# A change to a kernel

A Trainium2 kernel in raw Bass. Each change is traced through the code before it is run; then its result is given, and at the end why.

## The inputs

From the reference program:

~~~python
D_MODEL = 1024
BATCH = 1
SEQ = 128
DEPTH = 1
DEC_BATCH = 1
DEC_SEQ = 128
PAST_LEN = 128
GRID_W = 64
EPS = 1e-6
SSM_WIDTH = D_MODEL // 2
SSM_GROUP = 16
SSM_GROUPS = SSM_WIDTH // SSM_GROUP
SSM_STATE = 64
MLA_HEADS = 8
QK_NOPE = 64
QK_ROPE = 32
V_DIM = 64
Q_RANK = 384
KV_RANK = 256
MLA_WIDTH = MLA_HEADS * V_DIM
MIX_WIDTH = SSM_WIDTH + MLA_WIDTH
IN_WIDTH = SSM_WIDTH + Q_RANK + KV_RANK + QK_ROPE
IN_SPLITS = (SSM_WIDTH, SSM_WIDTH + Q_RANK, SSM_WIDTH + Q_RANK + KV_RANK)
ROPE_BASE = 10000.0
Q_BLOCK = 128
N_KEYS = 128
N_EXPERTS = N_KEYS * N_KEYS
PEER_HEADS = 8
PEER_TOPK = 16
KEY_DIM = 128
TOKEN_BLOCK = 128
kernel_name = "hymba_s5_mla_peer_prefix_dit"
F32 = jnp.float32
~~~

The reference program's inputs, by name, type and shape:

~~~text
x_prompt: float32 [1, 128, 1024]
x_sample: float32 [1, 128, 1024]
c: float32 [1, 1024]
cache_ckv: float32 [1, 1, 128, 256]
cache_krope: float32 [1, 1, 128, 32]
state_ssm: float32 [1, 1, 2, 2, 32, 64]
c_ctx: float32 [1024]
w_mod: float32 [1, 1024, 6144]
b_mod: float32 [1, 6144]
norm1: float32 [1, 1024]
w_in: float32 [1, 1024, 1184]
ssm_lam_re: float32 [1, 2, 32, 64]
ssm_lam_im: float32 [1, 2, 32, 64]
ssm_log_dt: float32 [1, 2, 32]
ssm_b_re: float32 [1, 2, 32, 64, 16]
ssm_b_im: float32 [1, 2, 32, 64, 16]
ssm_c_re: float32 [1, 2, 32, 16, 64]
ssm_c_im: float32 [1, 2, 32, 16, 64]
ssm_d: float32 [1, 512]
w_glu: float32 [1, 512, 512]
q_norm: float32 [1, 384]
w_uq: float32 [1, 384, 768]
kv_norm: float32 [1, 256]
w_uk: float32 [1, 256, 512]
w_uv: float32 [1, 256, 512]
w_out: float32 [1, 1024, 1024]
norm2: float32 [1, 1024]
w_query: float32 [1, 1024, 2048]
sub_keys: float32 [1, 8, 2, 128, 128]
u_table: float32 [1, 16384, 1024]
v_table: float32 [1, 16384, 1024]
final_norm: float32 [1024]
~~~

## The kernel

This version passes the check below. Parts that the changes do not touch are left out, as marked.

~~~python
import math
from contextlib import ExitStack
import numpy as np
import concourse.bass as bass
from concourse import mybir
F32 = mybir.dt.float32
U32 = mybir.dt.uint32
ALU = mybir.AluOpType
ACT = mybir.ActivationFunctionType
AX = mybir.AxisListType
P = 128
G = 2
D = 1024
KD = D // P
EPS = 1e-6
# ... lines 16 to 18 left out
DT = 2 * TILES
# ... lines 20 to 25 left out
QKV = QR + ROPE + KVR
# ... lines 27 to 29 left out
PH, TOPK, NKEYS = 8, 16, 128
HI = PH * 2
PICKS = PH * TOPK
BATCH = 4
NB = PICKS // BATCH
# ... lines 35 to 44 left out
LOW = -3.0e38
TWO_PI = 6.283185
LATE, LATE2, SPARE = 16, 17, 18
RING = 4096
PAGES = [(f"mod0.{k}", (0, 1, 2, 3, 4, 5, 0, 1)[k]) for k in range(8)]
# ... lines 50 to 56 stand in the diff
BY_TANH = [28, 29, 30, 31]
CUBE, ROOT = 0.044715, math.sqrt(2.0 / math.pi)
# ... lines 59 to 65 stand in the diff
    for pick in range(PICKS * G):
        if pick in arriving:
            queue.insert(0, (arriving[pick], None))
        page_, prior = queue.pop(0)
# ... lines 70 to 75 left out
        if pick not in ADDED and (page_ != 15 or pick >= 45):
# ... lines 77 to 83 left out
def bank_plan():
    order = [("mq0", 5), ("xT_0_0", 6), ("xT_0_1", 7), ("xT_1_0", 0), ("xT_1_1", 1), ("mcol", 4), ("W_0_0", 2), ("W_0_1", 3),
             ("W_1_0", 5), ("W_1_1", 4), ("u_0", 6), ("u_1", 7), ("u_2", 2), ("u_3", 3),
             ("W_2_0", 4), ("W_2_1", 5), ("cq_0", 6), ("kv_0", 7), ("W_3_0", 2), ("W_3_1", 3), ("mq1", 3), ("K", 4)]
    five = [1, 2, 6, 7, 0]
# ... lines 89 to 97 stand in the diff
             "row_g1_1_0", "row_g1_1_1", "qry_0_2", "h2T_1_0", "sc_0_2", "h2T_1_1", "back_1_0", "back_1_1",
             "qry_1_0", "sc_1_0", "qry_1_1", "sc_1_1", "qry_0_3", "sc_0_3", "qry_1_2", "sc_1_2", "qry_1_3", "sc_1_3",
             "row_g2_0_0", "row_g2_0_1", "row_g2_1_0", "row_g2_1_1"]
    order += [(n, four[i % 4]) for i, n in enumerate(names)]
    order += [(f"acc_{g}_{h}", 2 * g + h) for g in range(G) for h in range(2)]
    plan, uses = {}, [0] * 8
    for name, bank in order:
# ... lines 105 to 110 left out
def layer(nc, x_prompt, x_sample, consts_in, powers_in, w_mod01, w_mod2, b_mod, w_in_u, w_in_qkv, bmat, cmat,
# ... lines 112 to 115 left out
    ROW, ROW_BEFORE, ROW_USE = row_plan()
    with ExitStack() as ctx:
        def sb(name, shape, dt=F32):
            return ctx.enter_context(nc.sbuf_tensor(name, shape, dt))
        def sem(name):
            return ctx.enter_context(nc.semaphore(name))
# ... lines 122 to 128 left out
        mem = sb("mem", [P, MEM])
        late = sb("late", [P, 6176])
        yb = sb("yb", [P, 2048])
        spare_page = sb("spare_page", [P, PAGE])
        x = sb("x", [P, G, D])
        h = sb("h", [P, G, D])
        hT = sb("hT", [P, KD, G * P])
        mixT = hT
        modrow = sb("modrow", [P, 3, 512])
        brow = sb("brow", [P, 512])
        scol = sb("scol", [P, KD, 32])
        krope = sb("krope", [P, 3, ROPE])
        cqT1 = sb("cqT1", [P, QR])
        ones0 = sb("ones0", [P, 2 * SL])
# ... lines 143 to 149 stand in the diff
            cut[name] = consts[:, at:at + n]
            at += n
        ccol = cut["ccol"].rearrange("p (k g) -> p k g", k=KD)
# ... lines 153 to 159 left out
        def part(n):
            o[0] += n
            return small[:, o[0] - n:o[0]]
        msx, rstd = part(2), part(2)
        ms_a, rstd_a = part(4), part(4)
        ms_2, rstd_2 = part(2), part(2)
        ms_f, rstd_f = part(2), part(2)
        rad4 = part(DT)
        hlast = part(2 * DT)
        pair_sel = part(4)
        acol, bcol = part(G * KD).rearrange("p (g k) -> p g k", g=G), part(G * KD).rearrange("p (g k) -> p g k", g=G)
        mx, nb, rs, rr = part(8), part(8), part(8), part(8)
        dots, gel, wts = part(SLOTS), part(SLOTS), part(SLOTS)
        krt = part(2 * ROPE).rearrange("p (i a d) -> p i a d", i=2, a=1)
        ssum, rsum = part(2), part(2)
# ... lines 175 to 180 stand in the diff
            o[0] += n
            return mem[:, o[0] - n:o[0]]
        tops = part(64).rearrange("p (i n) -> p i n", i=4)
        topi = part(64).bitcast(U32).rearrange("p (i n) -> p i n", i=4)
        topf = part(64).rearrange("p (i n) -> p i n", i=4)
        best = part(UP).rearrange("p (a n) -> p a n", a=2)
        pos = part(UP).bitcast(U32).rearrange("p (a n) -> p a n", a=2)
        halves = part(2 * UP).bitcast(U32).rearrange("p (a r n) -> p a r n", a=2, r=2)
        halvesf, numbers = (part(2 * UP).rearrange("p (a r n) -> p a r n", a=2, r=2) for _ in range(2))
        def page(n):
            if n == SPARE:
# ... lines 192 to 219 left out
        qryT = yb[:, 0:512].rearrange("p (i n) -> p i n", i=4)
# ... lines 221 to 229 left out
        class Attention:
            def __init__(self, g):
# ... lines 232 to 236 left out
                turned = far if g else late
# ... lines 238 to 254 left out
        tmpB = [late[:, 1024:2048], yb[:, 512:1536]]
# ... lines 256 to 258 left out
        keys_sb = page(10).rearrange("p (i n) -> p i n", i=HI)
# ... lines 260 to 269 left out
        filled = [sem(f"bank{b}_filled") for b in range(8)]
        emptied = [sem(f"bank{b}_emptied") for b in range(8)]
        landed = {p: sem(f"page{p}_landed") for p in (0, 1, 2, 3, 4, 5, 6, 7, 8, 9, 13, 14, 15, LATE, LATE2)}
        uq_tail_in = sem("uq_tail_in")
        mod_used = sem("mod_used")
        consts_here, powers_in_, x_in, b_in, c_in, brow_in, late_in = (
            sem(n) for n in ("consts_here", "powers_here", "x_in", "b_in", "c_in", "brow_in", "late_in"))
        kvb_in, keys_in, fn_in, cache_in = (sem(n) for n in ("kvb_in", "keys_in", "fn_in", "cache_in"))
        act_step, dve_step, pool_step, pool_set = sem("act_step"), sem("dve_step"), sem("pool_step"), sem("pool_set")
        silu_ready, dt_ready, lrp_ready, mag_ready, arg_ready, sine_ready, coef_used = (
            sem(n) for n in ("silu_ready", "dt_ready", "lrp_ready", "mag_ready", "arg_ready", "sine_ready", "coef_used"))
        angle_ready, tab_ready, xpow_ready, x0_ready, lag0_ready, ypow_ready = (
            sem(n) for n in ("angle_ready", "tab_ready", "xpow_ready", "x0_ready", "lag0_ready", "ypow_ready"))
        sqx_ready, rstdx_ready, xn_ready = sem("sqx_ready"), sem("rstdx_ready"), sem("xn_ready")
        cols_ready = sem("cols_ready")
        sqa_ready, rstda_ready, latent_ready, ckv_ready, krope_ready = (
            sem(n) for n in ("sqa_ready", "rstda_ready", "latent_ready", "ckv_ready", "krope_ready"))
        rad4_ready, dec_ready, bu_ready, bu_used, prod_ready, v_ready, g_ready, qd_ready, qp_ready, last_ready = (
            sem(n) for n in ("rad4_ready", "dec_ready", "bu_ready", "bu_used", "prod_ready", "v_ready", "g_ready",
                             "qd_ready", "qp_ready", "last_ready"))
        sum_ready, out_used, cols2_ready, rootd_ready = (sem(n) for n in ("sum_ready", "out_used", "cols2_ready", "rootd_ready"))
        qkv_used, first_ready = sem("qkv_used"), sem("first_ready")
        ut_in, toep_in = ([sem(f"{n}_in{c}") for c in range(NC)] for n in ("ut", "toep"))
        y_ready, ysb_ready, ysh_ready, y_read, yg_ready, ygh_ready, ssm_ready = (
            sem(n) for n in ("y_ready", "ysb_ready", "ysh_ready", "y_read", "yg_ready", "ygh_ready", "ssm_ready"))
        q_ready, k_ready, nb_ready, exp_ready, rr_ready, probs_ready = (
            sem(n) for n in ("q_ready", "k_ready", "nb_ready", "exp_ready", "rr_ready", "probs_ready"))
        g1_ready, sq2_ready, rstd2_ready, h2_ready, g2_ready = (
            sem(n) for n in ("g1_ready", "sq2_ready", "rstd2_ready", "h2_ready", "g2_ready"))
        scores_ready, best_ready, gexp_ready, idx_ready, gates_ready = (
            sem(n) for n in ("scores_ready", "best_ready", "gexp_ready", "idx_ready", "gates_ready"))
        row_landed = {p: sem(f"row{p}_landed") for p in sorted(set(ROW))}
        dots_ready, gel_ready, wts_ready, diag_ready, row_free, row_added = (
# ... lines 303 to 308 stand in the diff
        def wait_filled(eng, name):
            b, n = plan[name]
            eng.wait_ge(filled[b], n)
# ... lines 312 to 316 left out
        def page_at(name):
            return PAGES[ORDER[name]][1]
# ... lines 319 to 326 left out
        MOD = [f"mod0.{k}" for k in range(8)] + [f"mod1.{k}" for k in range(8)] + [f"mod2{s}.{i}" for s in "ab" for i in range(4)]
        SRC = {f"mod{q}.{k}": w_mod01[q, k] for q in range(2) for k in range(KD)}
        SRC |= {f"mod2{s}.{i}": w_mod2["ab".index(s), i] for s in "ab" for i in range(4)}
# ... lines 330 to 334 left out
        LAST_USE = {"in_u.0": "u_3", "in_u.1": "u_3", "qkv.0": "kv_1", "qkv.1": "kv_1", "qkv.2": "kv_1", "uq": "q_1_1", "ukv": "v2", "glu": "glu1", "out0.1": "mix_1_0", "out1.1": "mix_1_1",
# ... lines 336 to 338 left out
        def _(sp):
            def wait_used(name):
                if name in MOD:
                    sp.wait_ge(mod_used, MOD.index(name) + 1)
                else:
                    wait_filled(sp, LAST_USE[name])
            def load(name):
                n, at_ = ORDER[name], page_at(name)
                prior = [p for p, where in PAGES[:n] if where == at_]
                if prior:
                    wait_used(prior[-1])
                src = SRC[name]
                sp.dma_start(page(at_)[:, 0:src.shape[1]], src).then_inc(landed[at_], 16)
# ... lines 352 to 380 left out
            for name in ("qkv.0", "qkv.1", "qkv.2", "mod1.0"):
                load(name)
# ... lines 383 to 385 left out
            load("uq")
            sp.dma_start(page(0)[:, 1344:1728], w_uq[:, 1920:2304]).then_inc(uq_tail_in, 16)
            load("ukv")
            inputs_to_chunks(3)
            for n in range(ORDER["mod1.1"], ORDER["mod1.4"]):
                load(PAGES[n][0])
            for c in range(NC):
                kernel_windows(c)
                load(f"mod1.{4 + c}")
            load("glu")
            load("out0.1")
            sp.wait_ge(last_ready, 2 * NC)
            load("mod2a.0")
            sp.wait_ge(y_ready, 2)
            load("out1.1")
            load("out0.0")
            sp.wait_ge(y_ready, NC)
            for n in range(ORDER["mod2a.1"], ORDER["mod2b.0"]):
                load(PAGES[n][0])
            sp.dma_start(page(10), keys).then_inc(keys_in, 16)
            wait_filled(sp, "at0")
# ... lines 407 to 417 stand in the diff
            sp.dma_start(fnb, final_norm.to_broadcast([P, D])).then_inc(fn_in, 16)
            for g, y in enumerate((y_prompt, y_sample)):
                sp.wait_ge(y_out_ready, g + 1)
# ... lines 421 to 425 left out
        def _(pe):
# ... lines 427 to 433 left out
            def arrived(name):
                at_ = page_at(name)
                pe.wait_ge(landed[at_], 16 * sum(where == at_ for _, where in PAGES[:ORDER[name] + 1]))
# ... lines 437 to 441 left out
            def quad_step(q, k):
# ... lines 443 to 449 left out
                if k < KD - 1:
                    mm.then_inc(mod_used, 1)
                else:
                    finish(mm, name)
                    wait_filled(pe, name)
                    pe.sem_inc(mod_used, 1)
# ... lines 456 to 461 left out
            def pair_step(s, i):
                name, j0 = f"mq2{s}", 2 * "ab".index(s)
                out = start(name) if i == 0 else bank(name)
                arrived(f"mod2{s}.{i}")
                w = weight(f"mod2{s}.{i}", 512, 4)
                if i == 3 and s == "b":
                    pair_bias(out, j0)
                for k in range(2):
                    for j in range(2):
                        at_ = 64 * k + 32 * j
                        mm = pe.matmul(out[at_:at_ + 32, :], scol[:, 2 * i + k, :], w[:, 2 * k + j, :],
                                       start=i == 0, stop=i == 3, tile_position=(0, at_))
                if i < 3:
                    mm.then_inc(mod_used, 1)
                else:
                    finish(mm, name)
                    wait_filled(pe, name)
                    pe.sem_inc(mod_used, 1)
                if i == 0 and s == "a":
                    pair_bias(out, j0)
# ... lines 482 to 575 left out
            def latents(g, ks):
                if ks[0] == 0:
                    start(f"cq_{g}")
                    start(f"kv_{g}")
                out, out2_ = bank(f"cq_{g}"), bank(f"kv_{g}")
                for k in ks:
                    arrived(f"qkv.{k // 3}")
                    w = page(page_at(f"qkv.{k // 3}"))[:, QKV * (k % 3):QKV * (k % 3) + QKV]
                    mm = pe.matmul(out[:, 0:QR + ROPE], hT[:, k, P * g:P * g + P], w[:, 0:QR + ROPE], start=k == 0, stop=k == KD - 1)
                    if k == KD - 1:
                        finish(mm, f"cq_{g}")
                    mm = pe.matmul(out2_[:, 0:KVR], hT[:, k, P * g:P * g + P], w[:, QR + ROPE:QKV], start=k == 0, stop=k == KD - 1)
                    if k == KD - 1:
                        finish(mm, f"kv_{g}")
                    elif g and k % 3 == 2:
                        mm.then_inc(qkv_used, 1)
# ... lines 592 to 659 left out
            def gate_projection(g, ks):
                arrived("glu")
                w, out = weight("glu", SSM, 4), bank(f"glu{g}") if ks[0] else start(f"glu{g}")
                for k in ks:
                    for c in range(NC):
                        mm = pe.matmul(out[:, P * c:P * c + P], w[:, k, P * c:P * c + P], yT[:, k, g, :],
                                       start=k == 0 and c == 0, stop=k == 3 and c == NC - 1)
                if ks[-1] == 3:
                    finish(mm, f"glu{g}")
            def out_projection(g, half, ks, first=False, last=False):
                name = f"mix_{g}_{half}"
                out = start(name) if first else bank(name)
                for i, k in enumerate(ks):
                    arrived(f"out{half}.{k // 4}")
                    mixed = ygh[:, 1, k, :] if g and k < 4 else mixT[:, k, P * g:P * g + P]
                    mm = pe.matmul(out, mixed, weight(f"out{half}.{k // 4}", 512, 4)[:, k % 4, :],
                                   start=first and i == 0, stop=last and i == len(ks) - 1)
                if last:
                    finish(mm, name)
                elif g and ks[-1] == 3:
                    mm.then_inc(out_used, 1)
            def columns_turned():
                wait_emptied(pe, "mq1")
                transposes("mcs", [modrow[:, 1, P * q:P * q + P] for q in range(4)])
                wait_emptied(pe, "mq2a")
# ... lines 685 to 692 left out
            def turned_back(g, q):
                wait_emptied(pe, f"h2T_{g}_{q}")
                transposes(f"back_{g}_{q}", [hT[:, k, P * g:P * g + P] for k in range(4 * q, 4 * q + 4)])
# ... lines 696 to 710 left out
            def first_queries():
                name = "qry_0_0a"
                out = start(name)
                for q in range(2):
                    wait_emptied(pe, f"h2T_0_{q}")
                    arrived(f"query0.{q}")
                    w = weight(f"query0.{q}", 512, 4)
                    for i in range(2):
                        for k in range(4):
                            mm = pe.matmul(out[:, P * i:P * i + P], w[:, k, P * i:P * i + P], hT[:, 4 * q + k, 0:P],
                                           start=q == 0 and i == 0 and k == 0, stop=q == 1 and i == 1 and k == 3)
                finish(mm, name)
            def second_queries():
# ... lines 724 to 741 stand in the diff
                    for half in range(2):
                        start(f"acc_{g}_{half}")
                pe.wait_ge(diag_ready, summed_rank(pick))
                for half in range(2):
                    mm = pe.matmul(bank(f"acc_{g}_{half}"), diag[:, pick % DEEP, :],
                                   row_of(pick)[:, D + 512 * half:D + 512 * half + 512], start=first, stop=last)
                    if last:
                        finish(mm, f"acc_{g}_{half}")
                if not last:
                    mm.then_inc(row_free, 1)
                elif g == 0:
                    wait_filled(pe, "acc_0_1")
                    pe.sem_inc(row_free, 1)
# ... lines 755 to 814 left out
            pair_step("a", 0)
# ... lines 816 to 821 left out
            gate_projection(0, (0, 1))
            attended(0)
            gate_projection(0, (2, 3))
            pair_step("a", 1)
# ... lines 826 to 854 stand in the diff
                if pick == 3:
                    latents_turned(1)
                elif pick in (4, 5):
# ... lines 858 to 916 left out
                elif pick in (104, 105, 106, 107):
                    if pick == 104:
                        wait_emptied(pe, "mq2b")
# ... lines 920 to 923 left out
        def _(act):
            n = [0]
            def step(ins):
                n[0] += 1
                ins.then_inc(act_step, 1)
                act.wait_ge(act_step, n[0])
            def evacuate(dst, src, name):
                wait_filled(act, name)
                empties(act.copy(dst, src), name)
            def decays(u):
                act.wait_ge(g_ready, 2 * (u - 1))
                for a in range(8):
                    act.activation(dec[:, u % 2, a, :], ones0[:, :], ACT.Copy, scale=rad4[:, 8 * u + a:8 * u + a + 1]).then_inc(dec_ready, 1)
# ... lines 937 to 954 left out
            def latent_squares(g):
                for i, (name, width) in enumerate(((f"cq_{g}", QR), (f"kv_{g}", KVR))):
                    wait_filled(act, name)
                    act.activation(att[g].cqn[:, 0:width] if i == 0 else att[g].ckvn[:, g, :], bank(name)[:, 0:width], ACT.Square,
                                   accum_out=ms_a[:, 2 * g + i:2 * g + i + 1]).then_inc(sqa_ready, 1)
                act.copy(krope[:, 2 * g, :], bank(f"cq_{g}")[:, QR:QR + ROPE]).then_inc(krope_ready, 1)
            def latents_scaled(g):
# ... lines 962 to 966 left out
                empties(act.activation(a.ckvn[:, g, :], bank(f"kv_{g}")[:, 0:KVR], ACT.Copy,
                                       scale=rstd_a[:, 2 * g + 1:2 * g + 2]), f"kv_{g}")
                wait_emptied(act, f"cq_{g}")
                wait_emptied(act, f"kv_{g}")
                act.sem_inc(latent_ready, 1)
# ... lines 972 to 1009 left out
            def attention_exp(g, heads=(0, HEADS)):
# ... lines 1011 to 1019 left out
                if heads[1] == HEADS:
                    for q in range(a.banks):
                        wait_emptied(act, f"s_{g}_{q}")
                    act.sem_inc(exp_ready, 1)
# ... lines 1024 to 1027 left out
            def gate_evac(g):
                if g:
                    act.wait_ge(ssm_ready, 1)
                wait_filled(act, f"glu{g}")
                empties(act.activation(th, bank(f"glu{g}").rearrange("p (c t) -> p c t", c=NC), ACT.Tanh, scale=0.5), f"glu{g}")
# ... lines 1033 to 1035 left out
            def spread_evac(v, g, half, dst, signal):
                evacuate(dst[:, 512 * half:512 * half + 512], bank(f"row_{v}_{g}_{half}"), f"row_{v}_{g}_{half}")
                wait_emptied(act, f"row_{v}_{g}_{half}")
                act.sem_inc(signal, 1)
            def root_spread(g):
                act.wait_ge(rstd2_ready, g + 1)
                act.activation(root_diag[g], ident, ACT.Copy, scale=rstd_2[:, g:g + 1]).then_inc(rootd_ready, 1)
            def normed_evac(g, q):
                wait_filled(act, f"h2T_{g}_{q}")
                act.wait_ge(cols2_ready, 1)
                for i in range(4):
                    k = 4 * q + i
                    ins = act.activation(hT[:, k, P * g:P * g + P], bank(f"h2T_{g}_{q}")[:, P * i:P * i + P], ACT.Identity,
                                         bias=bcol[:, g, k:k + 1], scale=acol[:, g, k:k + 1])
                    if i == 3:
                        empties(ins, f"h2T_{g}_{q}")
            def back_evac(g):
                for q in range(2):
                    evacuate(h[:, g, 512 * q:512 * q + 512], bank(f"back_{g}_{q}"), f"back_{g}_{q}")
                for q in range(2):
                    wait_emptied(act, f"back_{g}_{q}")
                act.sem_inc(h2_ready, 1)
            def query(g, n):
                evacuate(qryT, bank(f"qry_{g}_{n}").rearrange("p (i n) -> p i n", i=4), f"qry_{g}_{n}")
            def scored(g, n):
                evacuate(s_sb[4 * g + n], bank(f"sc_{g}_{n}"), f"sc_{g}_{n}")
                wait_emptied(act, f"sc_{g}_{n}")
# ... lines 1063 to 1069 stand in the diff
                wait_emptied(act, name)
                act.sem_inc(scores_ready, 1)
            def soft_exp(found, lo, n_):
                act.wait_ge(best_ready, found)
                cut_ = gate[:, lo:lo + n_]
                act.activation(cut_, cut_, ACT.Exp).then_inc(gexp_ready, 1)
            def weigh(pick):
                slot, scalar = pick % DEEP, pick % SLOTS
                cut_ = slice(scalar, scalar + 1)
                act.wait_ge(dots_ready, pick + 1)
                if pick in BY_TANH:
                    s_ = dots[:, cut_]
                    step(act.activation(inner, s_, ACT.Square, scale=math.sqrt(CUBE)))
                    step(act.activation(inner, inner, ACT.Identity, scale=s_, bias=s_))
                    step(act.activation(inner, inner, ACT.Tanh, scale=ROOT))
                    step(act.activation(half_dot, s_, ACT.Copy, scale=0.5))
                    act.activation(gel[:, cut_], inner, ACT.Identity, scale=half_dot, bias=half_dot).then_inc(gel_ready, 1)
                else:
                    act.activation(gel[:, cut_], dots[:, cut_], ACT.Gelu_apprx_tanh).then_inc(gel_ready, 1)
                act.wait_ge(gates_ready, pick // BATCH + 1)
# ... lines 1090 to 1092 left out
                act.activation(wts[:, cut_], gel[:, cut_], ACT.Copy, scale=gate[:, pick:pick + 1]).then_inc(wts_ready, 1)
# ... lines 1094 to 1098 left out
                act.activation(diag[:, slot, :], ident, ACT.Copy, scale=wts[:, cut_]).then_inc(diag_ready, 1)
# ... lines 1100 to 1108 left out
            act.activation(cang, cang, ACT.Sin, scale=-TWO_PI, bias=half_pi[:, :]).then_inc(sine_ready, 1)
            act.wait_ge(x_in, 32)
            for g in range(G):
                act.activation(h[:, g, :], x[:, g, :], ACT.Square, accum_out=msx[:, g:g + 1]).then_inc(sqx_ready, 1)
            act.wait_ge(rstdx_ready, 1)
            for g in range(G):
                act.activation(h[:, g, :], x[:, g, :], ACT.Copy, scale=rstd[:, g:g + 1]).then_inc(xn_ready, 1)
# ... lines 1116 to 1121 left out
            for r in range(2):
                act.activation(ypow[:, r, :, 0:6:5, :], cm[:, r, :, :].unsqueeze(2).to_broadcast([P, DT, 2, SP_]), ACT.Copy,
                               scale=1.0 - 2.0 * r).then_inc(lag0_ready, 1)
            act.wait_ge(angle_ready, 1)
            act.activation(tabs[:, 1, :, :], tabs[:, 1, :, :], ACT.Sin, scale=TWO_PI).then_inc(tab_ready, 1)
            input_evac(0)
            act.activation(tabs[:, 0, :, :], tabs[:, 0, :, :], ACT.Sin, scale=-TWO_PI, bias=half_pi[:, :]).then_inc(tab_ready, 1)
# ... lines 1129 to 1143 left out
            act.sem_inc(q_ready, 1)
# ... lines 1145 to 1158 left out
            evacuate(modrow[:, 1, :], bank("mq1"), "mq1")
# ... lines 1160 to 1165 left out
            act.wait_ge(yg_ready, 1)
            act.activation(ygh.rearrange("p g c t -> p c g t"), yT, ACT.Copy, scale=0.5).then_inc(ygh_ready, 1)
            attended_evac(0)
# ... lines 1169 to 1181 stand in the diff
            step(act.copy(hlT, bank("hlast")[0:2 * DT, 0:P]))
            act.sem_inc(emptied[plan["hlast"][0]], 1)
            act.dma_start(new_ssm, hlT).then_inc(ssm_stored, 16)
            act.wait_ge(ckv_stored, 2 * 16)
            back_evac(0)
            evacuate(brow[:, :], bank("mq2b"), "mq2b")
            soft_exp(1, 0, TOPK)
            for pick in range(PICKS * G):
# ... lines 1190 to 1217 left out
                elif pick in BY_TANH:
                    two = 2 * BY_TANH.index(pick)
# ... lines 1220 to 1262 left out
        def _(pool):
            n = [0]
            def step(ins):
                n[0] += 1
                ins.then_inc(pool_step, 1)
                pool.wait_ge(pool_step, n[0])
# ... lines 1269 to 1279 left out
            def inverse_root(out, src, width, sem_, count, signal):
                pool.wait_ge(sem_, count)
                for lo, hi, w in width:
                    step(pool.tensor_scalar(src[:, lo:hi], src[:, lo:hi], 1.0 / w, EPS, ALU.mult, ALU.add))
                pool.tensor_tensor(out, src, half_neg[:, 0:src.shape[1]], ALU.pow).then_inc(signal, 1)
# ... lines 1285 to 1302 left out
            def s5_sums(u):
# ... lines 1304 to 1311 left out
                for r, op in ((0, ALU.add), (1, ALU.subtract)):
# ... lines 1313 to 1315 left out
            def s5_turns(u):
# ... lines 1317 to 1319 left out
                for r in range(2):
                    pool.wait_ge(qp_ready, 2 * u + 2)
                    pool.tensor_tensor(view(u, r), view(u, r), view(u, 2 + r), ALU.add).then_inc(sum_ready, 1)
            def s5_last(u):
                pool.wait_ge(sum_ready, 2 * u + 2)
                hl = hlast.rearrange("p (d r c j) -> p d r c j", d=2, r=2, c=NC)
                for r in range(2):
                    pool.tensor_copy(hl[:, :, r, u, :], view(u, r)[:, :, 0, CHUNKS].rearrange("p (d j) -> p d j", d=2)).then_inc(last_ready, 1)
            def available(page_, pick):
                if page_ == SPARE:
                    return
                if page_ == 15:
                    if pick < 45:
                        pool.wait_ge(mod_used, MOD.index("mod2b.2") + 1)
# ... lines 1334 to 1340 stand in the diff
                    pool.wait_ge(out_used, 1 + (2, 13).index(page_))
                elif page_ == 0:
                    wait_filled(pool, "q_1_1")
                elif page_ in (6, 7):
                    pool.wait_ge(sq2_ready, 2)
                elif page_ in (1, 14):
                    wait_filled(pool, "qry_1_2")
                else:
                    wait_filled(pool, "qry_1_3")
# ... lines 1350 to 1356 stand in the diff
                elif ROW_BEFORE[pick] in ADDED:
# ... lines 1358 to 1365 stand in the diff
                    s5_sums(u + 1)
                if u == 1:
                    inverse_root(rstd_a[:, 0:2], ms_a[:, 0:2], [(0, 1, QR), (1, 2, KVR)], sqa_ready, 2, rstda_ready)
                if u == 2:
                    pool.wait_ge(latent_ready, 1)
                    pool.wait_ge(kvb_in, 16)
# ... lines 1372 to 1378 stand in the diff
                    inverse_root(rstd_a[:, 2:4], ms_a[:, 2:4], [(0, 1, QR), (1, 2, KVR)], sqa_ready, 4, rstda_ready)
                if pick == 53:
                    inverse_root(rstd_2[:, 1:2], ms_2[:, 1:2], [(0, 1, D)], sq2_ready, 2, rstd2_ready)
                if pick == 4 * (NB + 8):
                    inverse_root(rstd_f[:, 0:1], ms_f[:, 0:1], [(0, 1, D)], sqf_ready, 1, rstdf_ready)
            inverse_root(rstd_f[:, 1:2], ms_f[:, 1:2], [(0, 1, D)], sqf_ready, 2, rstdf_ready)
        @block.vector
        def _(dve):
            n = [0]
            def step(ins):
                n[0] += 1
                ins.then_inc(dve_step, 1)
                dve.wait_ge(dve_step, n[0])
            def tt(out, a, b, op):
                step(dve.tensor_tensor(out, a, b, op))
# ... lines 1394 to 1397 left out
            tt(lr, lre, dtv, ALU.mult)
            dve.wait_ge(powers_in_, 16)
            dve.tensor_tensor(mag, powers, by_power(lr), ALU.mult).then_inc(lrp_ready, 1)
            tt(turns, lim, dtv, ALU.mult)
            step(dve.tensor_scalar(kturn, turns, INV_2PI, MAGIC, ALU.mult, ALU.add))
            step(dve.tensor_scalar(kturn, kturn, MAGIC, None, ALU.subtract))
            step(dve.scalar_tensor_tensor(turns, kturn, -C1, turns, ALU.mult, ALU.add))
            step(dve.scalar_tensor_tensor(turns, kturn, -C2, turns, ALU.mult, ALU.add))
# ... lines 1406 to 1468 left out
            dve.sem_inc(cols_ready, 1)
# ... lines 1470 to 1482 left out
            dve.tensor_tensor(ya, ya, spare, ALU.subtract).then_inc(ypow_ready, 1)
# ... lines 1484 to 1486 left out
            dve.scalar_tensor_tensor(yb_, yb_, -1.0, spare, ALU.mult, ALU.subtract).then_inc(ypow_ready, 1)
            dve.wait_ge(ypow_ready, 2)
            dve.sem_inc(coef_used, 1)
            def s5_products(u):
# ... lines 1491 to 1497 left out
                dve.sem_inc(bu_used, 1)
            def s5_scans(u):
# ... lines 1500 to 1503 left out
                for r in range(2):
                    dve.wait_ge(v_ready, 2 * u + r + 1)
                    dve.tensor_tensor_scan(work[u][:, 2 * r + 1, :], dec[:, u % 2, :, :].rearrange("p a n -> p (a n)"),
                                           work[u][:, 2 * r, :], 0.0, ALU.mult, ALU.add).then_inc(g_ready, 1)
# ... lines 1508 to 1522 left out
            def gated(g):
                dve.wait_ge(ygh_ready, 1)
                wait_emptied(dve, f"glu{g}")
                dve.scalar_tensor_tensor(ygh[:, 1, :, :] if g else mixT[:, 0:4, 0:P], th, 1.0, ygh[:, g, :, :],
                                         ALU.add, ALU.mult).then_inc(ssm_ready, 1)
# ... lines 1528 to 1541 left out
            def residual(g, half):
                name, cut_ = f"mix_{g}_{half}", slice(512 * half, 512 * half + 512)
                dve.wait_ge(g1_ready, 2 * g + 2)
                wait_filled(dve, name)
                empties(dve.tensor_tensor(tmpB[g][:, cut_], bank(name), g1b[g][:, cut_], ALU.mult), name)
                wait_emptied(dve, name)
                tt(x[:, g, cut_], x[:, g, cut_], tmpB[g][:, cut_], ALU.add)
            def norm_columns():
                wait_filled(dve, "mcs")
                wait_filled(dve, "mcc")
                sh = bank("mcs").rearrange("p (q j c) -> p c q j", q=4, j=4)
                sc = bank("mcc").rearrange("p (q j c) -> p c q j", q=4, j=4)
                for half in range(2):
                    ks = slice(4 * half, 4 * half + 4)
                    step(dve.tensor_copy(bcol[:, :, ks], sc[:, 0:G, :, 2 + half]))
                    step(dve.scalar_tensor_tensor(acol[:, :, ks], sc[:, 0:G, :, half], 1.0, bcol[:, :, ks], ALU.add, ALU.add))
                    tt(acol[:, :, ks], acol[:, :, ks], n2col[:, ks].unsqueeze(1).to_broadcast([P, G, 4]), ALU.mult)
                    step(dve.tensor_copy(bcol[:, :, ks], sh[:, 0:G, :, 2 + half]))
                dve.sem_inc(cols2_ready, 1)
                dve.sem_inc(emptied[plan["mcs"][0]], 1)
                dve.sem_inc(emptied[plan["mcc"][0]], 1)
            def normed_first():
                wait_filled(dve, "h2T_0_0")
                for k in range(4):
                    ins = dve.tensor_scalar(hT[:, k, 0:P], bank("h2T_0_0")[:, P * k:P * k + P], acol[:, 0, k:k + 1], bcol[:, 0, k:k + 1],
                                            ALU.mult, ALU.add)
                    if k == 3:
                        empties(ins, "h2T_0_0")
            def square_sum(g):
# ... lines 1571 to 1576 stand in the diff
                step(dve.tensor_tensor(tmp[:, 0], src, cs, ALU.mult))
                for r in range(2):
                    for s_ in range(2):
                        at_, of = 16 * r + 8 * s_, 16 * r + 8 * (1 - s_)
                        step(dve.tensor_tensor(tmp[:, 1, :, at_:at_ + 8], src[:, :, of:of + 8], sn[:, :, at_:at_ + 8], ALU.mult))
                tail(dve.tensor_tensor(dst, tmp[:, 0], tmp[:, 1], ALU.add))
# ... lines 1583 to 1588 left out
            def tables_first(u, heads):
                dve.wait_ge(scores_ready, heads[1] if u == 0 else SCORED.index(u) + 1)
                tables = slice(2 * heads[0], 2 * heads[1])
                keys_ = [s_sb[u][:, NKEYS * r:NKEYS * r + NKEYS] for r in range(2 * heads[0], 2 * heads[1])]
                top8(keys_, s2, tops[:, tables], topi[:, tables], 0)
            def tables_second(heads):
                lo, hi = heads
                n_, tables = hi - lo, slice(2 * lo, 2 * hi)
                top8([s2[:, r, :] for r in range(2 * n_)], s2, tops[:, tables], topi[:, tables], 8)
                step(dve.tensor_copy(topf[:, tables], topi[:, tables]))
                pair = tops[:, tables].rearrange("p (a r) n -> p a r n", r=2)
                wide = [P, n_, TOPK, TOPK]
                step(dve.tensor_tensor(cand[:, lo:hi].rearrange("p a (i j) -> p a i j", i=TOPK),
                                       pair[:, :, 0, :].unsqueeze(3).to_broadcast(wide),
                                       pair[:, :, 1, :].unsqueeze(2).to_broadcast(wide), ALU.add))
# ... lines 1604 to 1624 left out
            def top8(rows, spare, out_v, out_i, first_):
                for r, row in enumerate(rows):
                    last = dve.max(out_v[:, r, first_:first_ + 8], row)
                step(last)
                for r, row in enumerate(rows):
                    last = dve.max_index(out_i[:, r, first_:first_ + 8], out_v[:, r, first_:first_ + 8], row)
                    if first_ == 0:
                        last = dve.match_replace(spare[:, r, :], out_v[:, r, 0:8], row, LOW)
# ... lines 1633 to 1635 left out
            def number(u, heads=(0, 2), ranks=(0, TOPK)):
# ... lines 1637 to 1653 left out
                dve.sem_inc(idx_ready, (hi - lo) * m // BATCH)
            def normalise(u, part_, heads=(0, 2)):
# ... lines 1656 to 1661 left out
                dve.sem_inc(gates_ready, n_ * BATCH)
            def product(pick):
# ... lines 1664 to 1666 left out
                dve.wait_ge(row_landed[ROW[pick]], 16 * ROW_USE[pick])
                dve.tensor_tensor_reduce(out=row[:, 0:D], in0=row[:, 0:D], in1=h[:, pick // PICKS, :],
                                         scale=1.0, scalar=0.0, op0=ALU.mult, op1=ALU.add,
                                         accum_out=dots[:, slot:slot + 1]).then_inc(dots_ready, 1)
# ... lines 1671 to 1681 left out
            def add_experts(g):
# ... lines 1683 to 1695 left out
                dve.tensor_tensor_reduce(out=out2, in0=x[:, g, :], in1=x[:, g, :], scale=1.0, scalar=0.0,
                                         op0=ALU.mult, op1=ALU.add, accum_out=ms_f[:, g:g + 1]).then_inc(sqf_ready, 1)
# ... lines 1698 to 1718 left out
            softmax_max(0, 1)
            skip(2)
            softmax_sum(0)
# ... lines 1722 to 1741 stand in the diff
                    add_row(pick - 2)
                if pick in (1, 2):
                    search(0, 4 + pick)
# ... lines 1745 to 1753 left out
                elif pick in FIRST_SEARCH:
                    search(1, FIRST_SEARCH.index(pick))
# ... lines 1756 to 1760 left out
                elif pick == 44:
                    residual(1, 0)
                elif pick == 46:
                    residual(1, 1)
                    square_sum(1)
# ... lines 1766 to 1780 left out
    half = ROPE // 2
# ... lines 1782 to 1787 left out
def by_unit(a):
# ... lines 1789 to 1792 left out
    order = (n + 3, n + 4) + tuple(range(n)) + (n + 1, n, n + 2)
# ... lines 1794 to 1806 left out
    return np.eye(P, dtype=np.float32).reshape(P, 2, STEP, SP_).transpose(0, 2, 1, 3).reshape(P, P)
def modulation_steps(w):
    w = np.asarray(w).reshape(KD, P, 12, 512)
    first = w[:, :, 0:8].reshape(KD, P, 2, 2048).transpose(2, 0, 1, 3)
    last = w[:, :, 8:12].reshape(4, 2, P, 2, 2, 512).transpose(3, 0, 2, 1, 4, 5).reshape(2, 4, P, 2048)
# ... lines 1812 to 1816 left out
def kernel(**inputs):
# ... lines 1818 to 1834 left out
    arrays = {
# ... lines 1836 to 1839 left out
        "w_in_qkv": by_partition(np.concatenate([w_in[:, SSM:SSM + QR], w_in[:, SSM + QR + KVR:], w_in[:, SSM + QR:SSM + QR + KVR]],
                                                axis=1), QKV)[0],
# ... lines 1842 to 1861 left out
~~~

## The check

Each version is built for the chip and then run in the instruction-level simulator with its race detector on. The run must end, and the outputs must be finite and agree with the reference within bounds. A version can fail by a data race, a semaphore race, a deadlock, NaN or inf, wrong values, a read of memory that it has not written, or a refusal by the build. The simulator fills memory that was never written with NaN and refuses most reads of bytes that still belong to an earlier tile.

## Change 1, to the kernel above

~~~diff
--- before.py
+++ after.py
@@ -50,7 +50,7 @@
 PAGES += [("in_u.0", 2), ("in_u.1", 3), ("qkv.0", 4), ("qkv.1", 5), ("qkv.2", 0), ("mod1.0", 1), ("uq", 6), ("ukv", 7)]
 PAGES += [(f"mod1.{k}", 1 + k % 3) for k in range(1, 8)] + [("glu", 3), ("out0.1", 1)]
 PAGES += [("mod2a.0", 15), ("out1.1", 14), ("out0.0", 2), ("mod2a.1", 8), ("out1.0", 13), ("mod2a.2", 9), ("mod2a.3", 15), ("query0.0", 8), ("query0.1", 9)]
-PAGES += [(f"mod2b.{i}", (15, 3)[i % 2]) for i in range(4)]
+PAGES += [(f"mod2b.{i}", (15, LATE2)[i % 2]) for i in range(4)]
 PAGES += [("query1.0", LATE2), ("query1.1", LATE), ("query2.0", 1), ("query2.1", 14), ("query3.0", 8), ("query3.1", 9)]
 ORDER = {name: n for n, (name, _) in enumerate(PAGES)}
 SCORED = [0, 0, 1, 2, 4, 5, 3, 6, 7]
@@ -59,7 +59,7 @@
 FIRST_SEARCH = [15, 16, 17, 18, 20, 21, 22, 24, 25, 27]
 SEARCH = {2: (54, 1), 3: (77, 2)} | {u: (32 * u - 30, 2) for u in range(4, 8)}
 def row_plan():
-    free = [SPARE, 15, 3, 4, 5, 2, 13]
+    free = [SPARE, 3, 4, 15, 5, 2, 13]
     arriving = {11: 0, 45: 15, 54: 6, 55: 7, 86: 1, 87: 14, 92: 8}
     rows, before, uses, queue = [], [], [], [(p, None) for p in free]
     count = {}
@@ -89,9 +89,9 @@
     names = ["cqT_0", "ckvT_0", "q_0_0", "q_0_1", "k0", "v0", "qT_0_0", "qT_0_1", "kT_0_0", "kT_0_1", "s_0_0", "s_0_1"]
     order += [(n, five[i % 5]) for i, n in enumerate(names)]
     order += [("pT_0_0", 7), ("pT_0_1", 1), ("row_g1_0_0", 0), ("row_g1_0_1", 6), ("glu0", 4), ("at0", 2)]
-    order += [("mix_0_0", 0), ("mix_0_1", 7), ("mq2a", 3), ("mcs", 1), ("mcc", 2), ("glu1", 6), ("cq_1", 4), ("kv_1", 5),
-              ("h2T_0_0", 1), ("h2T_0_1", 2), ("mq2b", 3), ("qry_0_0a", 6), ("sc_0_0a", 7), ("qry_0_0b", 1), ("sc_0_0b", 2),
-              ("hlast", 7), ("back_0_0", 6), ("back_0_1", 7), ("mix_1_0", 2), ("mix_1_1", 6)]
+    order += [("mix_0_0", 0), ("mix_0_1", 7), ("mq2a", 3), ("mcs", 1), ("mcc", 2), ("glu1", 0), ("cq_1", 4), ("kv_1", 5),
+              ("h2T_0_0", 1), ("h2T_0_1", 2), ("mq2b", 3), ("qry_0_0a", 6), ("sc_0_0a", 6), ("qry_0_0b", 1), ("sc_0_0b", 2),
+              ("hlast", 6), ("back_0_0", 7), ("back_0_1", 7), ("mix_1_0", 2), ("mix_1_1", 6)]
     four = [7, 4, 5, 3]
     names = ["cqT_1", "ckvT_1", "q_1_0", "q_1_1", "qry_0_1", "k1", "sc_0_1", "k2", "v1", "v2", "kT_1_0", "kT_1_1", "kT_2_0", "kT_2_1",
              "qT_1_0", "qT_1_1", "s_1_0", "s_1_1", "s_1_2", "s_1_3", "pT_1_0", "pT_1_1", "pT_1_2", "pT_1_3", "at1",
@@ -143,7 +143,7 @@
         half_neg = sb("half_neg", [P, 4])
         half_pi = sb("half_pi", [P, 1])
         consts = sb("consts", [P, sum(n for _, n in CONSTS)])
-        small = sb("small", [P, 819])
+        small = sb("small", [P, 826])
         psum = ctx.enter_context(nc.psum_tensor("psum", [P, 8, 512], F32))
         cut, at = {}, 0
         for name, n in CONSTS:
@@ -175,6 +175,8 @@
         idx = part(PICKS * G).bitcast(U32)
         gate = part(PICKS * G)
         first_idx = part(1).bitcast(U32)
+        second_idx = part(1).bitcast(U32)
+        second_sums, second_numbers, second_gap, second_lead = part(2), part(2), part(1), part(1)
         inner, half_dot = part(1), part(1)
         o = [12 * PAGE + DEEP * P]
         def part(n):
@@ -303,6 +305,10 @@
             sem(n) for n in ("dots_ready", "gel_ready", "wts_ready", "diag_ready", "row_free", "row_added"))
         sqf_ready, rstdf_ready, y_out_ready, stored = sem("sqf_ready"), sem("rstdf_ready"), sem("y_out_ready"), sem("stored")
         ckv_stored, ssm_stored = sem("ckv_stored"), sem("ssm_stored")
+        low_added, low_squared, second_ready = sem("low_added"), sem("low_squared"), sem("second_ready")
+        ms_low = msx[:, 0:1]
+        first_qT = yb[:, 1536:2048].rearrange("p (i n) -> p i n", i=4)
+        low_squares = h[:, 0, 512:1024]
         block = ctx.enter_context(nc.Block())
         def bank(name):
             return psum[:, plan[name][0], :]
@@ -407,11 +413,11 @@
             sp.dma_start(att[1].ckvn[:, 0, :], cache_ckv).then_inc(cache_in, 16)
             load("mod2b.0")
             load("mod2b.1")
-            load("query1.0")
-            load("mod2b.2")
             sp.wait_ge(sq2_ready, 1)
             load("query1.1")
+            load("mod2b.2")
             load("mod2b.3")
+            load("query1.0")
             for n in range(ORDER["query2.0"], len(PAGES)):
                 load(PAGES[n][0])
             sp.wait_ge(best_ready, 8)
@@ -724,18 +730,18 @@
                 start("qry_0_0b")
                 query_part("qry_0_0b", 0, 0, 2)
                 finish(query_part("qry_0_0b", 0, 0, 3), "qry_0_0b")
-            def score_parts(name, n, parts):
+            def score_parts(name, n, parts, turned=qryT):
                 pe.wait_ge(keys_in, 16)
                 out = start(name)
                 for i in parts:
-                    mm = pe.matmul(out[:, P * i:P * i + P], qryT[:, i, :], keys_sb[:, 4 * n + i, :], start=True, stop=True)
+                    mm = pe.matmul(out[:, P * i:P * i + P], turned[:, i, :], keys_sb[:, 4 * n + i, :], start=True, stop=True)
                 finish(mm, name)
             def scores(g, n):
                 wait_emptied(pe, f"qry_{g}_{n}")
                 score_parts(f"sc_{g}_{n}", n, range(4))
             def first_scores(half):
                 wait_emptied(pe, f"qry_0_0{'ab'[half]}")
-                score_parts(f"sc_0_0{'ab'[half]}", 0, range(2 * half, 2 * half + 2))
+                score_parts(f"sc_0_0{'ab'[half]}", 0, range(2 * half, 2 * half + 2), first_qT)
             def accumulate(pick):
                 g, first, last = pick // PICKS, pick % PICKS == 0, pick % PICKS == PICKS - 1
                 if first:
@@ -826,29 +832,32 @@
             wait_emptied(pe, "at0")
             out_projection(0, 0, range(4, 8), first=True)
             out_projection(0, 1, range(4, 8), first=True)
+            pe.wait_ge(ssm_ready, 1)
+            out_projection(0, 0, range(4), last=True)
+            out_projection(0, 1, range(4), last=True)
             pair_step("a", 2)
             pair_step("a", 3)
-            pe.wait_ge(ssm_ready, 1)
-            out_projection(0, 0, range(4), last=True)
+            gate_projection(1, (0,))
             columns_turned()
-            out_projection(0, 1, range(4), last=True)
-            gate_projection(1, (0, 1, 2, 3))
-            pair_step("b", 0)
             normed_turned(0, 0)
             normed_turned(0, 1)
+            gate_projection(1, (1,))
+            first_queries()
+            turned_back(0, 0)
+            first_scores(0)
+            gate_projection(1, (2, 3))
+            pair_step("b", 0)
             pe.wait_ge(y_read, NC)
-            latents(1, (0,))
-            first_queries()
+            latents(1, (0, 1, 2))
+            second_queries()
+            first_scores(1)
             pair_step("b", 1)
-            first_scores(0)
-            second_queries()
             pair_step("b", 2)
-            first_scores(1)
+            latents(1, (3, 4, 5))
             finish(pe.transpose(start("hlast")[0:2 * DT, 0:P], hlast, ident), "hlast")
-            turned_back(0, 0)
             turned_back(0, 1)
             pair_step("b", 3)
-            latents(1, (1, 2, 3, 4, 5, 6, 7))
+            latents(1, (6, 7))
             for half in range(2):
                 out_projection(1, half, range(4), first=True)
             for pick in range(PICKS * G):
@@ -1063,7 +1072,7 @@
                 act.sem_inc(scores_ready, 1)
             def first_query(half):
                 name, two = f"qry_0_0{'ab'[half]}", slice(2 * half, 2 * half + 2)
-                evacuate(qryT[:, two, :], bank(name).rearrange("p (i n) -> p i n", i=4)[:, two, :], name)
+                evacuate(first_qT[:, two, :], bank(name).rearrange("p (i n) -> p i n", i=4)[:, two, :], name)
             def first_scored(half):
                 name, two = f"sc_0_0{'ab'[half]}", slice(256 * half, 256 * half + 256)
                 evacuate(s_sb[0][:, two], bank(name)[:, two], name)
@@ -1169,13 +1178,14 @@
             gate_evac(0)
             act.dma_start(new_ckv, ckv_out).then_inc(ckv_stored, 16)
             act.dma_start(new_krope, krope[:, 0, :]).then_inc(ckv_stored, 16)
+            act.wait_ge(low_added, 1)
+            act.activation(low_squares, x[:, 0, 0:512], ACT.Square, accum_out=ms_low).then_inc(low_squared, 1)
             evacuate(modrow[:, 2, :], bank("mq2a"), "mq2a")
-            gate_evac(1)
             root_spread(0)
             normed_evac(0, 1)
-            act.wait_ge(ssm_ready, 2)
             first_query(0)
             first_scored(0)
+            gate_evac(1)
             first_query(1)
             first_scored(1)
             wait_filled(act, "hlast")
@@ -1334,7 +1344,7 @@
                     else:
                         wait_filled(pool, "at1")
                 elif page_ == 3:
-                    pool.wait_ge(mod_used, MOD.index("mod2b.3") + 1)
+                    wait_filled(pool, "glu1")
                 elif page_ in (4, 5):
                     pool.wait_ge(qkv_used, page_ - 3)
                 elif page_ in (2, 13):
@@ -1350,7 +1360,9 @@
             def gather(pick):
                 if pick == 0:
                     pool.wait_ge(first_ready, 1)
-                elif pick == 1 or pick % BATCH == 0:
+                elif pick == 1:
+                    pool.wait_ge(second_ready, 1)
+                elif pick == 2 or pick % BATCH == 0:
                     pool.wait_ge(idx_ready, pick // BATCH + 1)
                 if ROW_BEFORE[pick] is None:
                     available(ROW[pick], pick)
@@ -1358,8 +1370,9 @@
                     pool.wait_ge(row_added, added_rank(ROW_BEFORE[pick]))
                 else:
                     pool.wait_ge(row_free, summed_rank(ROW_BEFORE[pick]))
+                number_ = (first_idx, second_idx)[pick] if pick < 2 else idx[:, pick:pick + 1]
                 pool.indirect_dma_start(row_of(pick), None, uv_table,
-                                        bass.IndirectOffsetOnAxis(ap=idx[:, pick:pick + 1] if pick else first_idx, axis=0)).then_inc(row_landed[ROW[pick]], 16)
+                                        bass.IndirectOffsetOnAxis(ap=number_, axis=0)).then_inc(row_landed[ROW[pick]], 16)
             s5_sums(0)
             for u in range(NC):
                 if u + 1 < NC:
@@ -1372,7 +1385,11 @@
                     pool.tensor_tensor(ckv_out, att[0].ckvn[:, 0, :], kvb, ALU.mult).then_inc(ckv_ready, 1)
                 s5_turns(u)
                 s5_last(u)
-            inverse_root(rstd_2[:, 0:1], ms_2[:, 0:1], [(0, 1, D)], sq2_ready, 1, rstd2_ready)
+            pool.wait_ge(low_squared, 1)
+            step(pool.tensor_scalar(ms_low, ms_low, 1.0 / D, EPS, ALU.mult, ALU.add))
+            pool.wait_ge(sq2_ready, 1)
+            step(pool.tensor_scalar(ms_2[:, 0:1], ms_2[:, 0:1], 1.0 / D, ms_low, ALU.mult, ALU.add))
+            pool.tensor_tensor(rstd_2[:, 0:1], ms_2[:, 0:1], half_neg[:, 0:1], ALU.pow).then_inc(rstd2_ready, 1)
             for pick in range(PICKS * G):
                 gather(pick)
                 if pick == 4:
@@ -1571,6 +1588,18 @@
                 dve.tensor_tensor_reduce(out=tmpB[g], in0=x[:, g, :], in1=x[:, g, :], scale=1.0, scalar=0.0,
                                          op0=ALU.mult, op1=ALU.add, accum_out=ms_2[:, g:g + 1]).then_inc(sq2_ready, 1)
                 dve.wait_ge(sq2_ready, g + 1)
+            def prompt_squares():
+                high = x[:, 0, 512:D]
+                dve.tensor_tensor_reduce(out=tmpB[0][:, 512:D], in0=high, in1=high, scale=1.0, scalar=0.0,
+                                         op0=ALU.mult, op1=ALU.add, accum_out=ms_2[:, 0:1]).then_inc(sq2_ready, 1)
+                dve.wait_ge(sq2_ready, 1)
+            def second_number():
+                other = slice(1, None, -1)
+                tt(second_sums, tops[:, 0, 0:2], tops[:, 1, other], ALU.add)
+                step(dve.scalar_tensor_tensor(second_numbers, topi[:, 0, 0:2], float(NKEYS), topi[:, 1, other], ALU.mult, ALU.add))
+                tt(second_lead, second_sums[:, 0:1], second_sums[:, 1:2], ALU.is_ge)
+                tt(second_gap, second_numbers[:, 0:1], second_numbers[:, 1:2], ALU.subtract)
+                dve.scalar_tensor_tensor(second_idx, second_gap, second_lead, second_numbers[:, 1:2], ALU.mult, ALU.add).then_inc(second_ready, 1)
             def rotary(dst, src, tmp, heads, tail):
                 cs = rope[:, 0:1, :].to_broadcast([P, heads, ROPE])
                 sn = rope[:, 1:2, :].to_broadcast([P, heads, ROPE])
@@ -1722,20 +1751,22 @@
             probs_scaled(0)
             skip(3)
             gated(0)
+            residual(0, 0)
+            dve.sem_inc(low_added, 1)
+            residual(0, 1)
+            prompt_squares()
             norm_columns()
-            residual(0, 0)
-            residual(0, 1)
-            square_sum(0)
-            gated(1)
             normed_first()
             tables_first(0, (0, 1))
             dve.scalar_tensor_tensor(first_idx, topi[:, 0, 0:1], float(NKEYS), topi[:, 1, 0:1], ALU.mult, ALU.add).then_inc(first_ready, 1)
+            second_number()
             tables_second((0, 1))
             pairs_first((0, 1))
             number(0, (0, 1), (0, 8))
             pairs_second(0, (0, 1))
             number(0, (0, 1), (8, TOPK))
             normalise(0, 0, (0, 1))
+            gated(1)
             for pick in range(PICKS * G):
                 product(pick)
                 if pick - 2 in ADDED:
~~~

### Trace

1. The diff, in order.
- `PAGES`: mod2b.1 and mod2b.3 move from page 3 to LATE2.
- `row_plan`: free order is now SPARE, 3, 4, 15, 5, 2, 13.
- `bank_plan`: glu1 6→0, sc_0_0a 7→6, hlast 7→6, back_0_0 6→7.
- `small` grows 819→826; adds `second_idx` (1), sums and numbers (2+2), gap and lead (1+1).
- New semaphores `low_added`, `low_squared`, `second_ready`; views `ms_low`, `first_qT` (yb 1536:2048) and `low_squares` (h[:,0,512:1024]).
- SP: query1.1 is loaded earlier, query1.0 after mod2b.3.
- PE: first scores read `first_qT`; the main sequence is reordered, with glu1 split into (0,), (1,), (2,3).
- ACT: `first_query` writes `first_qT`; a low-half square is added; `act.wait_ge(ssm_ready, 2)` is removed; `gate_evac(1)` comes later.
- Pool: page 3 waits for glu1; pick 1 uses `second_idx`; the root is formed from two sums.
- DVE: `prompt_squares`, `second_number`; residuals come before `norm_columns`; `gated(1)` moves after `normalise`.

2. Pages. Before mod2b.0, page 15 held mod2a.3; mod2b.2 waits for mod2b.0 used and mod2b.3 for mod2b.1. query1.0 waits for mod2b.3. Page 3 now ends with glu, so `wait_filled(pool, "glu1")` covers its last read. The first picks take SPARE (0), 3 (1), 4 (2), 15 (3). Page 4 needs `qkv_used >= 1`, given at k=2. Page 15 needs mod2b.2 used. Whoever reuses page 15 between pick 3 and pick 45 is in omitted lines, so that stays open.

3. Does the `small` growth match? 1 + 2 + 2 + 1 + 1 = 7 = 826 − 819. It matches.

4. Can the bank order deadlock? On PE, glu1 (bank 0) starts once DVE `residual(0, 0)` empties mix_0_0, which PE has already finished. mcs and mcc need modrow from mq2a. ACT evacuates that after `low_added`, which follows `residual(0, 0)`. h2T_0_0 (bank 1) waits for mcs, emptied by `norm_columns`; the root needs `low_squared` and `sq2_ready` 1, and both come before `norm_columns`. qry_0_0a and sc_0_0a share bank 6: PE waits for the query's emptying by ACT, then writes the scores. hlast waits for sc_0_0a.
back_0_0 and back_0_1 share bank 7. PE starts the second after ACT's `back_evac(0)` empties the first, and ACT gets there after hlast, which PE issued before `turned_back(0, 1)`. No cycle appears.

5. glu1 accumulation: `start=k == 0 and c == 0` occurs once, in bank 0. The PSUM page of the Trainium skill says that start clears the bits of the whole bank in the written quadrants, so the later columns overwrite first and then add. Groups interleaved between the three calls use banks 3, 1, 2, 6 and 7, so the partial sums survive.

6. The root: ACT writes sum(low²) into `ms_low`. Pool makes it low/D + EPS under `step`, then computes high/D + that. `low_added` is raised after the stepped `tt` of x, so the low half is complete. msx was last used for rstdx, on which ACT already waited. The value equals the old one.

7. The second number: element 0 is a0+b1 with number 128·i0+j1, element 1 is a1+b0 with 128·i1+j0. `is_ge` gives 1 or 0; gap·lead + number[1] selects the right one, and a tie goes to (0,1), the lower candidate index. Each intermediate is stepped, and the last instruction raises `second_ready`, which pick 1 awaits. Pick 2 then waits for `idx_ready >= 1`. `slice(1, None, -1)` needs a reversed access pattern; VectorE accepts a step of −1 by the skill, and whether the slicing helper takes it is not printed.

8. `first_qT` at yb 1536:2048 does not meet `qryT` (0:512) or `tmpB[1]` (512:1536). Whether yT or ygh lies there is in omitted lines. The same holds for earlier users of h[:,0,512:1024].

9. What went with the removed `act.wait_ge(ssm_ready, 2)`? `gated(1)` writes `ygh[:, 1, :, :]` and raises `ssm_ready` to 2. The reader is PE `out_projection(1, half, range(4), first=True)`, where `mixed = ygh[:, 1, k, :] if g and k < 4`. Its body waits only for `arrived(...)` and the bank in `start`. In the old kernel ACT waited for 2 before `first_query(0)`, and PE's `first_scores(0)` waited for that evacuation, so the read was ordered through ACT.

10. Does another path order it now? The PE waits after glu1 are followed one by one.
- `pair_step("b", i)`: arrival of mod2b pages, and bank 3 (mq2a) emptied by ACT; SP waits only for `sq2_ready` 1, `mod_used` and older events.
- `latents`: qkv arrival, and banks 4 and 5 emptied by ACT, in earlier work; `y_read` is earlier work.
- `second_queries` and `first_scores(1)`: h2T and qry emptied, by DVE `normed_first` and ACT. ACT runs `gate_evac(1)` before `first_query(1)`, but this is the producer of th for `gated(1)`, not a wait for its result.
- hlast: bank 6 emptied by ACT.
- `turned_back(0, 1)`: back_0_0 emptied by ACT, after hlast and `ckv_stored`.
- mix_1_0 (bank 2) needs sc_0_0b emptied, mix_1_1 (bank 6) needs hlast emptied; both by ACT.

None follows `gated(1)`. ACT's first wait on later DVE work, `soft_exp(1, ...)`, comes after `back_evac(0)` and the mq2b evacuation, and PE needs neither a result of it nor `ssm_ready` 2 before the projection. The only printed PE wait on that semaphore is `pe.wait_ge(ssm_ready, 1)`, met by `gated(0)`.

11. By time: DVE reaches `gated(1)` only after the tables, pairs, numbers and `normalise` of the first head, while PE may read `ygh[:, 1]` already. It would see 0.5·y without the gate. The write itself is a DVE instruction and the read a matmul on another engine; the overview in the Trainium skill says that engines run in parallel unless a semaphore orders them.

12. Weighing: steps 2 and 8 leave layouts unseen, and step 7 leaves a small builder risk. The unordered write and read of `ygh[:, 1]` is present on every schedule, since no chain of waits joins them. The forecast is that the race detector reports the pair: DVE `gated(1)` against the first `mix_1_0` matmuls.

Verdict before the run: it fails with a data race (chance of passing: 6 in 100).

### Result

The version failed with a data race.

~~~text
RaceCondition: Single-core race (core 0)
WRITE(h) without proper synchronization with prior op READ(h) which is PE instruction #907, but this WRITE is only synchronized with PE instructions through #898.
Prior Instruction I-1360 :  PE Matmult wait:S[page13_landed]>=16 out=[dt.float32@psum_set+3072:[[4096, 128], [1, 512]]] in=[dt.float32@mem_set+26624:[[34112, 128], [1, 512]], dt.float32@h_set+1536:[[2048, 128], [1, 128]]] start_tensor_calc=True stop_tensor_calc=False tile_size=(128, 128) tile_position=(0, 0) 
Current Instruction I-6816 : DVE TensorScalarPtr wait:S[bank0_emptied]>=6 out=[dt.float32@h_set+1536:[[2048, 128], [1, 512]]] in=[dt.float32@yb_set+1024:[[2048, 128], [1, 512]], 1, dt.float32@h_set+1536:[[2048, 128], [1, 512]]] op0=AluOpType.add reverse0=False op1=AluOpType.mult reverse1=False apply_transpose=False is_tensor_scalar_addr=False is_scalar_tensor_tensor=True is_tensor_tensor_scan=False negate_second_output=False  update:S[ssm_ready]++1
~~~

## Trying a fix

Steps 9 to 11 found this fault. The `WRITE(h)`, I-6816, is `gated(1)` on DVE. Prior PE #907 writes `psum_set+3072`, bank 6, and waits for page 13, hence `mix_1_1`. DVE's synchronization covers PE only through #898. PE needs its own wait for `ssm_ready` 2.

~~~diff
--- before.py
+++ after.py
@@ -859,4 +859,5 @@
             pair_step("b", 3)
             latents(1, (6, 7))
+            pe.wait_ge(ssm_ready, 2)
             for half in range(2):
                 out_projection(1, half, range(4), first=True)
~~~

The count 2 is reached only by `gated(1)`, so both projections read the gated half. No cycle appears: `normalise` before it likely needs `soft_exp(1, ...)`, whose ACT predecessors need `hlast`, both `back` banks and `mq2b`, all issued by PE before the new wait. The race detector had already reached `gated(1)`; later page reuse, `LATE2` and left-out readers remain as risks of a second hidden fault. Chance of passing: 77 in 100.

The patched version passed the check.

The pass confirms that a PE wait for `ssm_ready` 2 is enough in the simulator and brings no deadlock; the version was not run on a chip. It cures the fault. The wait stands directly before the two projections that read the gated half, so it adds no order to the PE work in front of them; what follows them on PE comes after `gated(1)` too. The printed code shows no second place to mend. That `normalise` needs `soft_exp(1, ...)` is a guess at left-out lines, marked likely.

## Why change 1 failed

`gated(1)` rewrites `ygh[:, 1, :, :]` in place, and PE reads it through `mixed = ygh[:, 1, k, :] if g and k < 4`. The rule is in the overview of the Trainium skill: engines run in parallel unless a semaphore orders them. A chip would be harmed too: the projection can take the ungated half of y. That is not run.

The trace in hindsight. The forecast was right, with the real cause. Steps 9 and 10 decided it.

Step 4 is false in "mcs and mcc need modrow from mq2a" as far as `mcs` goes: `columns_turned` waits for `mq1` and turns `modrow[:, 1, ...]` into `mcs` before it waits for `mq2a`. The absence of a cycle is not touched by this. Step 5 is false in "use banks 3, 1, 2, 6 and 7": the printed groups between the three `glu1` calls use 1, 2, 6 and 7; bank 3 belongs to `mq2a` before them and `mq2b` after. Step 12 is false in "the first `mix_1_0` matmuls" as the reported pair: the message names bank 6, `mix_1_1`; the `mix_1_0` reads were unordered as well.

The patched version settles, for the check, the reversed slice of step 7, and the layouts of steps 2 and 8, which rested on left-out lines. The runs showed no second fault.

To carry over. When a wait on one engine is deleted, list every engine that was ordered through that wait, and check that each access which relied on it is still ordered after the producer by some chain of waits.
